# A change to a kernel

A Trainium2 kernel in raw Bass. Each change is traced through the code before it is run; then its result is given, and at the end why.

## The inputs

From the reference program:

~~~python
D_MODEL = 1024
BATCH = 1
SEQ = 256
DEPTH = 1
NSA_HEADS = 8
NSA_KV_HEADS = 2
NSA_GROUP = NSA_HEADS // NSA_KV_HEADS
NSA_HEAD_DIM = 128
CMP_BLOCK = 32
CMP_STRIDE = 16
CMP_HIDDEN = 256
SEL_BLOCK = 64
SEL_TOPK = 16
WINDOW = 512
NSA_Q_BLOCK = 64
MLA_HEADS = 8
MLA_Q_RANK = 384
MLA_KV_RANK = 256
MLA_NOPE_DIM = 128
MLA_ROPE_DIM = 64
MLA_QK_DIM = MLA_NOPE_DIM + MLA_ROPE_DIM
MLA_V_DIM = 128
MLA_Q_BLOCK = 128
D_FF = 2816
CONV_WIDTH = 3
ROPE_THETA = 10000.0
NORM_EPS = 1e-6
NEG_INF = -1e30
SEL_FORCE = 1e9
W_NSA_Q = NSA_HEADS * NSA_HEAD_DIM
W_NSA_KV = NSA_KV_HEADS * NSA_HEAD_DIM
IN_SPLITS = (W_NSA_Q,
             W_NSA_KV, W_NSA_KV,
             W_NSA_KV, W_NSA_KV,
             W_NSA_KV, W_NSA_KV,
             3 * NSA_HEADS,
             MLA_Q_RANK, MLA_KV_RANK,
             MLA_ROPE_DIM,
             2 * D_MODEL)
IN_WIDTH = sum(IN_SPLITS)
IN_OFFSETS = tuple(int(v) for v in np.cumsum(IN_SPLITS)[:-1])
DEPTH_2 = 2
N_ODD = DEPTH_2 // 2
def setup_inputs(seed=0):
    out = dict(first_inputs(seed))
    for name, value in second_inputs(seed + 1).items():
        if name != "x":
            out[name + "_2"] = value
    return out
def setup_inputs(seed=0):
    import zlib
    import numpy as np
    out = dict(_drawn_inputs(seed))
    spreads = {}
    factors = {'attn_norm': 7.677,
     'nsa_q_norm': 8.0,
     'nsa_kc_norm': 8.0,
     'nsa_ks_norm': 8.0,
     'nsa_kw_norm': 8.0,
     'cmp_k_pe': 3.802,
     'mla_cq_norm': 8.0,
     'mla_ckv_norm': 8.0,
     'mla_q_norm': 8.0,
     'mla_k_norm': 8.0,
     'b_conv': 39.477,
     'b_pw1_2': 52.765,
     'ln_b_2': 121.58,
     'b_pw2_2': 71.248,
     'ffn_norm': 8.0,
     'cmp_v_pe': 2.955,
     'norm_mix_pre_2': 11.499,
     'norm_mix_post_2': 27.969,
     'norm_ffn_pre_2': 13.598,
     'norm_ffn_post_2': 27.461,
     'b_dw_2': 34.159,
     'ln_g_2': 40.904,
     'b_forget_2': 8.0}
    for name, (base, spread) in spreads.items():
        noise = np.random.default_rng([zlib.crc32(name.encode()), seed]).standard_normal(out[name].shape)
        drawn = base * np.exp(spread * noise) if base else spread * noise
        out[name] = __import__('jax').numpy.asarray(drawn.astype(out[name].dtype))
    for name, factor in factors.items():
        out[name] = (out[name] * factor).astype(out[name].dtype)
    return out
~~~

## The kernel

This version passes the check below. Parts that the changes do not touch are left out, as marked.

~~~python
from contextlib import ExitStack
import numpy as np
import concourse.bass as bass
from concourse import mybir
F32 = mybir.dt.float32
F32R = mybir.dt.float32r
ACT = mybir.ActivationFunctionType
ALU = mybir.AluOpType
AX = mybir.AxisListType.X
D, S = 1024, 256
NF = 22
NEG = -1e30
EPS = 1e-6
def _param_table():
    names = [("attn_norm", 8), ("ffn_norm", 8), ("b_ada", 48), ("c", 8), ("nsa_q_norm", 1), ("nsa_kc_norm", 1),
             ("nsa_ks_norm", 1), ("nsa_kw_norm", 1), ("q_sw", 1), ("ks_sw", 1), ("kw_sw", 1),
             ("cmp_k_pe", 32), ("cmp_v_pe", 32), ("mla_cq_norm", 3), ("mla_ckv_norm", 2),
             ("mq_nope", 1), ("mk_nope", 1), ("mq_rope", 1), ("mk_rope", 1), ("mq_rsw", 1), ("mk_rsw", 1),
             ("w_conv", 132), ("b_conv", 44), ("mix_pre", 16), ("mix_post", 16), ("ffn_pre", 16), ("ffn_post", 16),
             ("short", 12), ("b_pw1", 16), ("w_dw", 248), ("b_dw", 8), ("ln_g", 8), ("ln_b", 8), ("b_pw2", 8),
             ("b_forget", 8)]
    at, out = 0, {}
# ... lines 23 to 26 left out
PT_, NPAR = _param_table()
CT_ = {}
NCON = 0
# ... lines 30 to 34 left out
UNITS = {
# ... lines 36 to 44 left out
RAW = {"ada", "ck1", "ck2", "cv1", "cv2"}
class Eng:
    def __init__(self, e, sem):
        self.e, self.sem, self.n, self.seen = e, sem, 0, {}
    def wait(self, *toks):
        for t in toks:
            if t is None:
                continue
            if isinstance(t, list):
                self.wait(*t)
                continue
            sem, v = t
            if self.seen.get(sem.name, 0) < v:
                self.seen[sem.name] = v
                self.e.wait_ge(sem, v)
    def op(self, fn, *after):
        self.wait(*after)
        self.n += 1
        fn(self.e).then_inc(self.sem, 1)
        return (self.sem, self.n)
    def raw(self, fn, *after):
        self.wait(*after)
        fn(self.e)
    def dma(self, fn, sem, n, *after):
        self.wait(*after)
        fn(self.e).then_inc(sem, 16)
        return (sem, 16 * n)
class Bank:
    def __init__(self, t):
        self.t, self.free = t, []
def build(nc, ins, out):
    ctx = ExitStack()
    cnt = [0]
    def sb(shape, dt=F32, c=None, name=None):
        cnt[0] += 1
        return (c or ctx).enter_context(nc.sbuf_tensor(name or f"t{cnt[0]}", shape, dt))
    def sem(n):
        return ctx.enter_context(nc.semaphore(n))
    P, A, V, G, Y = (Eng(e, sem(n)) for e, n in ((nc.tensor, "s_pe"), (nc.scalar, "s_act"), (nc.vector, "s_dve"),
                                                 (nc.gpsimd, "s_pool"), (nc.sync, "s_sp")))
    def now():
        return [(E.sem, E.n) for E in (P, A, V, G)]
# ... lines 87 to 89 left out
    X = sb([128, 8, 256], name="X")
    t_par = Y.dma(lambda e: e.dma_start(par[:], ins["par"]), s_in[0], 1)
    def pc(name, i=0, n=1):
        a = PT_[name][0]
        return par[:, a + i:a + i + n]
    ones = sb([128, 128], name="ones")
    t_ones = V.op(lambda e: e.memset(ones[:], 1.0))
    def cc(name, a=0, b=None):
        o, k = CT_[name]
        return con[:, o + a:o + (k if b is None else b)]
    NR, NS = 5, 2
    rawt = [sb([128, 2048], name=f"raw{i}") for i in range(NR)]
# ... lines 102 to 104 left out
    order = []
    def seq(name, a=0, b=None):
        for i in range(a, len(UNITS[name]) if b is None else b):
            order.append((name, i))
    for i in range(4):
        seq("ada", 4 + i, 5 + i), seq("ada", i, i + 1)
        if i == 1:
            seq("win", 0, 1)
    seq("win", 1, 2)
    for i in range(6):
        seq("win", 2 + i, 3 + i)
        if i % 2:
            seq("ada", 8 + i // 2, 9 + i // 2)
    for n, a in (("ck", 11), ("cv", 13)):
        for i in range(4):
            seq(n + "1", i, i + 1)
            if i % 2:
                seq("ada", a + i // 2, a + i // 2 + 1)
        seq(n + "2")
    for i in range(3):
        seq("win", 10 + i, 11 + i)
        if i:
            seq("ada", 14 + i, 15 + i)
    seq("win", 8, 10)
    seq("wg")
    seq("uq"), seq("ukv")
    for i in range(8):
        seq("win", 13 + i, 14 + i)
        if i < 3:
            seq("ada", 17 + i, 18 + i)
    seq("wo")
    for i in range(22):
        seq("up", i, i + 1)
        if 4 <= i < 8:
            seq("ada", 16 + i, 17 + i)
    seq("down")
    seq("win2"), seq("wf2"), seq("wout2"), seq("f0"), seq("g0")
    seq("pw1"), seq("pw2"), seq("f1"), seq("g1")
    off = {}
    for n, us in UNITS.items():
        o = 0
        for i, (nk, w) in enumerate(us):
            off[(n, i)] = (o, nk, w)
            o += 128 * nk * w
    raw_free = [[] for _ in range(NR)]
# ... lines 150 to 153 left out
    def push_dma():
        i = st["dma"]
        if i >= len(order) or (i >= NR and i - NR not in gone):
            return
        st["dma"] += 1
        o, nk, w = off[order[i]]
        r = i % NR
        src = ins[order[i][0]][o:o + 128 * nk * w].rearrange("(p f) -> p f", p=128)
        t = Y.dma(lambda e: e.dma_start(rawt[r][:, 0:nk * w], src), s_w[r], i // NR + 1, *raw_free[r])
        slots[i] = dict(r=r, nk=nk, w=w, t=t)
    def push_split():
# ... lines 165 to 185 left out
        u.update(s=s, tok=tok)
        gone.add(i)
        push_dma()
        push_dma()
    def take(name, ahead=2):
        i = st["next"]
        st["next"] += 1
        assert order[i][0] == name, (order[i], name)
        while st["split"] < st["dma"] and (
                st["split"] <= i or (st["nsplit"] - st["nrel"] < NS and st["split"] <= i + ahead)):
            push_split()
        u = slots[i]
        u["i"] = i
        return u
    def release(u, tok):
        if "s" in u:
            split_free[u["s"]] = [tok]
            st["nrel"] += 1
        else:
            raw_free[u["r"]] = [tok]
            gone.add(u["i"])
            push_dma()
            push_dma()
# ... lines 209 to 214 left out
    banks = [Bank(ctx.enter_context(nc.psum_tensor(f"ps{i}", [128, 512], F32))) for i in range(8)]
    gb, mb = banks[0:3], banks[3:8]
    rot = {"g": 0, "m": 0}
    def gbank():
        rot["g"] += 1
        return gb[rot["g"] % 3]
    def mbank():
        rot["m"] += 1
        return mb[rot["m"] % 4]
    PR = ((0, 0), (0, 1), (1, 0))
    class Act:
        def __init__(self, nch, c=None):
            self.h, self.l = sb([128, nch, 256], F32R, c), sb([128, nch, 256], F32R, c)
            self.tok = [None] * nch
            self.used = []
        def hl(self):
            return (self.h, self.l)
    def split_act(act, k, src, after, n=1):
        h = A.op(lambda e: e.activation(act.h[:, k:k + n, :], src, ACT.Copy), after, *act.used)
        l = V.op(lambda e: e.tensor_tensor(act.l[:, k:k + n, :], src, act.h[:, k:k + n, :].bitcast(F32), ALU.subtract),
                 h, after, *act.used)
        for j in range(n):
            act.tok[k + j] = [h, l]
        return l
    def mm_fm(u, act, bank, col, first=True, k0=0, start=True, stop=True, last=True):
        P.wait(*bank.free) if first else None
        w, nk = u["w"], u["nk"]
        wt = (hit[u["s"]], lot[u["s"]])
        t = None
        fold = not (start and stop)
        for m in range(2):
            for kt in range(nk):
                P.wait(act.tok[k0 + kt], u["tok"][kt >= u["half"]])
                for j, (a, b) in enumerate(PR):
                    f = kt == 0 and j == 0 and (start and (m == 0 or not fold))
                    z = kt == nk - 1 and j == 2 and stop
                    lhs = wt[a][:, kt * w + col + m * 128:kt * w + col + m * 128 + 128]
                    rhs = act.hl()[b][:, k0 + kt, :]
                    dst = bank.t[:, m * 256:(m + 1) * 256]
                    fn = (lambda e, dst=dst, lhs=lhs, rhs=rhs, f=f, z=z:
                          e.matmul(dst, lhs, rhs, start=f, stop=z, skip_group_check=fold))
                    if m == 1 and kt == nk - 1 and j == 2:
                        t = P.op(fn)
                    else:
                        P.raw(fn)
        return t
    def mm_tm(u, act, bank, col, width):
        P.wait(*bank.free)
        w, nk = u["w"], u["nk"]
        wt = (hit[u["s"]], lot[u["s"]])
        for t in range(2):
            for kt in range(nk):
                P.wait(act.tok[kt], u["tok"][kt >= u["half"]])
                for j, (a, b) in enumerate(PR):
                    lhs = act.hl()[b][:, kt, t * 128:(t + 1) * 128]
# ... lines 270 to 278 left out
    H = Act(8)
    tmpc = ExitStack()
    sqt = [sb([128, 512], name=f"sq{i}") for i in range(2)]
    sq_free = [[], []]
# ... lines 283 to 286 left out
    tm_free = [[] for _ in range(4)]
    def tmp():
        cntr["tmp"] += 1
        i = cntr["tmp"] % 4
        return i, tm[i], tm_free[i]
    def v2(t):
        return t.rearrange("p (k t) -> p k t", t=256)
# ... lines 294 to 297 left out
        def __init__(self, n):
            self.bank, self.n, self.i, self.t = banks[7], n, 0, None
        def add(self, src, after, k=2, square=True):
            if square:
                cntr["sq"] += 1
                s = cntr["sq"] % 2
                sq = v2(sqt[s][:])[:, 0:k, :]
                t = A.op(lambda e: e.activation(sq, src, ACT.Square), after, *sq_free[s])
            else:
                sq, t = src, after
            P.wait(t)
            if self.i == 0:
                P.wait(*self.bank.free)
            for j in range(k):
                f, z = self.i == 0, self.i == self.n - 1
                self.i += 1
                fn = (lambda e, j=j, f=f, z=z: e.matmul(self.bank.t[:, 0:256], ones[:], sq[:, j, :], start=f, stop=z))
                if j == k - 1:
                    self.t = P.op(fn)
                else:
                    P.raw(fn, )
            if square:
                sq_free[s] = [self.t]
            return self.t
    def rstd_from(ps_ap, dim, after, n=256, eps=0):
        cntr["rst"] += 1
        s = cntr["rst"] % 2
        r = rst[s][:, 0:n]
        t1 = A.op(lambda e: e.activation(r, ps_ap, ACT.Ln, bias=epst[:, eps:eps + 1], scale=1.0 / dim),
                  after, t_eps, *rst_free[s])
        t2 = A.op(lambda e: e.activation(r, r, ACT.Exp, scale=-0.5), t1)
        return s, r, t1, t2
    def stat_of(src, src_toks):
        st_ = Stat(8)
        for k in range(0, 8, 2):
            st_.add(src[:, k:k + 2, :], [src_toks[k], src_toks[k + 1]])
        return st_
    def rms_parts(src, src_toks, gain, add, st_):
# ... lines 336 to 338 left out
        def lo(k, i, t, a, h):
            if add is None:
                fn = lambda e: e.tensor_tensor(H.l[:, k, :], t[:, 0:256], H.h[:, k, :].bitcast(F32), ALU.subtract)
            else:
                fn = lambda e: e.scalar_tensor_tensor(out=H.l[:, k, :], in0=t[:, 0:256], scalar=add(k),
                                                      in1=H.h[:, k, :].bitcast(F32), op0=ALU.add, op1=ALU.subtract)
            l = V.op(fn, h, a, *H.used)
            H.tok[k] = [h, l]
            tm_free[i] = [l]
        def chunk(k):
            i, t, fr = tmp()
            a = V.op(lambda e: e.scalar_tensor_tensor(out=t[:, 0:256], in0=src[:, k, :], scalar=gain(k), in1=r,
                                                      op0=ALU.mult, op1=ALU.mult), t2, src_toks[k], g_tok[0], *fr)
            rst_free[s] = [a]
            if add is None:
                h = A.op(lambda e: e.activation(H.h[:, k, :], t[:, 0:256], ACT.Copy), a, *H.used)
            else:
                h = A.op(lambda e: e.activation(H.h[:, k, :], t[:, 0:256], ACT.Identity, bias=add(k)), a, *H.used)
            pend.append((k, i, t, a, h))
            if len(pend) > 2:
                lo(*pend.pop(0))
        def finish():
            while pend:
                lo(*pend.pop(0))
        return chunk, finish
    def rms_h(src, src_toks, gain, add=None, st_=None):
        chunk, finish = rms_parts(src, src_toks, gain, add, st_ or stat_of(src, src_toks))
        for k in range(8):
            chunk(k)
        finish()
    g_tok = [None]
    V.wait(t_par)
    A.wait(t_par)
    x_toks = [t_x] * 8
    cs = sb([128, 8], name="cs")
    mod = sb([128, 48], name="mod")
    gmod = sb([128, 16], name="gmod")
    ce = sb([128, 8], name="ce")
    a = A.op(lambda e: e.activation(ce[:], pc("c", 0, 8), ACT.Exp, scale=-1.0))
    a = V.op(lambda e: e.tensor_scalar(ce[:], ce[:], 1.0, None, ALU.add), a)
    a = V.op(lambda e: e.reciprocal(ce[:], ce[:]), a)
    t_cs = V.op(lambda e: e.tensor_tensor(cs[:], pc("c", 0, 8), ce[:], ALU.mult), a)
    mod_tok = [None] * 48
    later = []
    def flush():
        while later:
            later.pop(0)()
    def ada_on_pe(ui, x):
        u = take("ada", 0)
        r = rawt[u["r"]]
        b = mbank()
        P.wait(*b.free)
        P.wait(u["t"], t_cs)
        for kt in range(8):
            fn = lambda e: e.matmul(b.t[0:1, 0:256], cs[:, kt:kt + 1], r[:, kt * 256:kt * 256 + 256], start=kt == 0,
                                    stop=kt == 7)
            t = P.op(fn) if kt == 7 else P.raw(fn)
        release(u, t)
        c = A.op(lambda e: e.activation(x[0:1, 0:256], b.t[0:1, 0:256], ACT.Copy), t)
        b.free = [c]
        def turn():
            b = mbank()
            P.wait(*b.free)
            P.wait(c)
            P.raw(lambda e: e.matmul(b.t[:, 0:1], x[0:1, 0:128], ones[0:1, 0:1], start=True, stop=True))
            p = P.op(lambda e: e.matmul(b.t[:, 1:2], x[0:1, 128:256], ones[0:1, 0:1], start=True, stop=True))
            e_ = V.op(lambda e: e.tensor_tensor(mod[:, 2 * ui:2 * ui + 2], b.t[:, 0:2], pc("b_ada", 2 * ui, 2), ALU.add), p)
            b.free = [e_]
            mod_tok[2 * ui] = mod_tok[2 * ui + 1] = e_
        later.append(turn)
    def ada_unit(ui, ahead=2, own=None):
        u = take("ada", ahead)
        i, x, fr = tmp() if own is None else (None, own, [])
        r = rawt[u["r"]]
        V.wait(u["t"], t_cs, *fr)
        t = [None, None]
        for kt in range(8):
            o = x[:, (kt % 2) * 256:(kt % 2) * 256 + 256]
            w = r[:, kt * 256:kt * 256 + 256]
            c1 = cs[:, kt:kt + 1]
            if kt < 2:
                t[kt] = V.op(lambda e: e.tensor_scalar(o, w, c1, None, ALU.mult))
            else:
                t[kt % 2] = V.op(lambda e: e.scalar_tensor_tensor(out=o, in0=w, scalar=c1, in1=o, op0=ALU.mult,
                                                                  op1=ALU.add), t[kt % 2])
        release(u, t[1])
        def sums():
            b = mbank()
            P.wait(*b.free)
            P.wait(t)
            for m in range(2):
                for j in range(2):
                    fn = lambda e: e.matmul(b.t[:, m:m + 1], x[:, j * 256 + m * 128:j * 256 + m * 128 + 128],
                                            ones[:, 0:1], start=j == 0, stop=j == 1)
                    if m == 1 and j == 1:
                        p = P.op(fn)
                    else:
                        P.raw(fn)
            if own is None:
                tm_free[i] = [p]
            e_ = V.op(lambda e: e.tensor_tensor(mod[:, 2 * ui:2 * ui + 2], b.t[:, 0:2], pc("b_ada", 2 * ui, 2), ALU.add), p)
            b.free = [e_]
            mod_tok[2 * ui] = mod_tok[2 * ui + 1] = e_
        later.append(sums)
    def win_part(u, b, k0, k1):
        if k0 == 0:
            P.wait(*b.free)
        wt = (hit[u["s"]], lot[u["s"]])
        for kt in range(k0, k1):
            P.wait(H.tok[kt], u["tok"][kt >= u["half"]])
# ... lines 449 to 456 left out
    def tail(j):
        later.pop(0)()
        later.pop(0)()
        g_tok[0] = V.op(lambda e: e.scalar_tensor_tensor(
            out=gmod[:, 2 * j:2 * j + 2], in0=mod[:, 8 + 2 * j:10 + 2 * j], scalar=1.0, in1=pc("attn_norm", 2 * j, 2),
            op0=ALU.add, op1=ALU.mult), mod_tok[9 + 2 * j])
        A.wait(mod_tok[2 * j])
        chunk(2 * j)
        chunk(2 * j + 1)
        finish()
# ... lines 467 to 469 left out
    for j in range(4):
        ada_unit(4 + j, 0, sums[j][0])
        ada_on_pe(j, sums[j][1])
        if j == 0:
# ... lines 474 to 508 left out
    def make_tab(n, g, gs, c, s, *after):
        G.op(lambda e: e.tensor_scalar(tabs[n][0][:], cc(c), pc(g), None, ALU.mult), *after)
        tab_tok[n] = G.op(lambda e: e.tensor_scalar(tabs[n][1][:], cc(s), pc(gs), None, ALU.mult))
# ... lines 512 to 518 left out
    def bc2(t, n=2):
        return t.unsqueeze(1).to_broadcast([128, n, 256])
    def rope_pair(z, zs_ap, tab, dst, rr, toks):
        C, S_ = tabs[tab]
        n = z.shape[1]
        C, S_ = (C[:] if tab != "plain" else C), (S_[:] if tab != "plain" else S_)
# ... lines 525 to 535 left out
        tm_free[i] = [t4]
        tm_free[j] = [t3]
        return t2, t4
    def head_pair(bank, t, tab, dst, norm, done):
        i, zt, fr = tmp()
        zc = A.op(lambda e: e.activation(zt[:], bank.t[:], ACT.Copy), t, *fr)
        if norm:
            cntr["sq"] += 1
            s = cntr["sq"] % 2
            sq = sqt[s]
            tq = A.op(lambda e: e.activation(sq[:], bank.t[:], ACT.Square), t, *sq_free[s])
        bank.free = [zc] + ([tq] if norm else [])
        def second():
            rr = None
            pmb = mbank()
            ps = P.op(lambda e: e.matmul(pmb.t[:], cc("perm64"), zt[:], start=True, stop=True), zc, *pmb.free)
            if norm:
                smb = mbank()
                tp = P.op(lambda e: e.matmul(smb.t[:], ones[:], sq[:], start=True, stop=True), tq, *smb.free)
                sq_free[s] = [tp]
                ri, r, ta, tb = rstd_from(smb.t[:], 128, tp, 512)
                smb.free = [ta]
                rr = (v2(r), tb)
            t2, t4 = rope_pair(v2(zt[:]), v2(pmb.t[:]), tab, dst, rr, [ps, zc])
            pmb.free = [t2]
            tm_free[i] = [t4, ps]
            if norm:
                rst_free[ri] = [t4]
            done(t4)
        later.append(second)
    q_tok, k_tok, v_tok = [], {}, {}
    xc_tok = [None, None]
    t_xb = [None, None]
    def make_xb(kv, pe, tx):
        for g in range(2):
            for jj in range(2):
                src = xc[kv][:, g, 16 * jj:16 * jj + 240].rearrange("p (n r) -> p n r", r=16)
                dst = xb[kv][:, 16 * jj:16 * jj + 16, 15 * g:15 * g + 15].rearrange("p r n -> p n r")
                pb = pc(pe, 16 * jj, 16).unsqueeze(1).to_broadcast([128, 15, 16])
                t_xb[kv] = G.op(lambda e: e.tensor_tensor(dst, src, pb, ALU.add), tx)
    head_pair(b0, t0, "plain", xc[0][:], False, lambda t: make_xb(0, "cmp_k_pe", t))
    u = take("win")
    b = gbank()
    t = mm_fm(u, H, b, 0)
    release(u, t)
    for E in (V, A, P):
        E.wait(t_con)
    t_xcv = A.op(lambda e: e.activation(xc[1][:], v2(b.t[:]), ACT.Copy), t)
    b.free = [t_xcv]
    make_xb(1, "cmp_v_pe", t_xcv)
    flush()
    for i in range(6):
        u = take("win")
        b = gbank()
        t = mm_fm(u, H, b, 0)
        release(u, t)
        flush()
        if i < 4:
            head_pair(b, t, "q", q[:, 2 * i:2 * i + 2, :], True, lambda t: q_tok.extend([t, t]))
        else:
            n, dst = (("ks", ks), ("kw", kw))[i - 4]
            head_pair(b, t, n, dst[:], True, lambda t, n=n: k_tok.update({n: t}))
        if i % 2:
            ada_unit(8 + i // 2)
    flush()
    def sigmoid_mul(dst, z, e1, after):
        a = A.op(lambda e: e.activation(e1, z, ACT.Exp, scale=-1.0), after)
        a = V.op(lambda e: e.tensor_scalar(e1, e1, 1.0, None, ALU.add), a)
        a = V.op(lambda e: e.reciprocal(e1, e1), a)
        return V.op(lambda e: e.tensor_tensor(dst, z, e1, ALU.mult), a)
    t_kc = t_vc = None
    for kv, nm in enumerate(("ck", "cv")):
        b = gbank()
        P.wait(*b.free)
        P.wait(t_xb[kv])
        for ui in range(4):
            u = take(nm + "1")
            P.wait(u["t"])
            r = rawt[u["r"]]
            for j in range(8):
                jj = ui * 8 + j
                fn = lambda e: e.matmul(b.t[0:30, 0:256], xb[kv][:, jj, :], r[:, j * 256:j * 256 + 256],
                                        start=jj == 0, stop=jj == 31)
                if j == 7:
                    t = P.op(fn)
                else:
                    P.raw(fn)
            release(u, t)
            flush()
            if ui % 2:
                ada_unit(11 + 2 * kv + ui // 2)
        zrow = hrow[kv]
        b2_ = mbank()
        tz = A.op(lambda e: e.activation(zrow[:], b.t[0:30, 0:256], ACT.Copy), t)
        b.free = [tz]
        P.wait(tz, *b2_.free)
        P.raw(lambda e: e.transpose(b2_.t[:, 0:30], zrow[:, 0:128], cc("ident")[0:30, 0:30]))
        t = P.op(lambda e: e.transpose(b2_.t[:, 32:62], zrow[:, 128:256], cc("ident")[0:30, 0:30]))
        z = b2_.t[:, 0:64].rearrange("p (m n) -> p m n", n=32)[:, :, 0:30]
        th = sigmoid_mul(hid[2 * kv][:], z, hid[2 * kv + 1][:], t)
        b2_.free = [th]
        u = take(nm + "2")
        r = rawt[u["r"]]
        b = gbank()
        P.wait(*b.free)
        P.wait(u["t"], th)
        if kv == 0:
            P.raw(lambda e, r=r, b=b: e.matmul(b.t[:, 0:30], r[:, 0:128], hid[0][:, 0, :], start=True, stop=False))
            t = P.op(lambda e, r=r, b=b: e.matmul(b.t[:, 0:30], r[:, 128:256], hid[0][:, 1, :], start=False, stop=True))
            release(u, t)
            cntr["sq"] += 1
            s = cntr["sq"] % 2
            tq = A.op(lambda e, b=b, s=s: e.activation(sqt[s][:, 0:30], b.t[:, 0:30], ACT.Square), t, *sq_free[s])
            smb = mbank()
            tp = P.op(lambda e, s=s, smb=smb: e.matmul(smb.t[:, 0:30], ones[:], sqt[s][:, 0:30], start=True, stop=True),
                      tq, *smb.free)
            sq_free[s] = [tp]
            ri, r_, ta, tb = rstd_from(smb.t[:, 0:30], 128, tp, 30)
            smb.free = [ta]
# ... lines 655 to 676 left out
    CK = sb([128, 6, 256], c=cp)
# ... lines 678 to 685 left out
    for i in range(3):
        u = take("win")
        b = gbank()
        t = mm_fm(u, H, b, 0)
        release(u, t)
        tc = A.op(lambda e, b=b, i=i: e.activation(CK[:, 2 * i:2 * i + 2, :], v2(b.t[:]), ACT.Copy), t, *bar)
        b.free = [tc]
        ck_tok += [tc, tc]
        flush()
        if i:
            ada_unit(14 + i)
    def latent_norm(act, k0, n, gn, st_):
        ri, r, ta, tb = rstd_from(st_.bank.t[:, 0:256], 128 * n, st_.t)
        st_.bank.free = [ta]
        lat = []
        def lo(k, i, t, a, h):
            l = V.op(lambda e: e.tensor_tensor(act.l[:, k, :], t[:, 0:256], act.h[:, k, :].bitcast(F32), ALU.subtract),
                     h, a, *act.used)
            act.tok[k] = [h, l]
            tm_free[i] = [l]
        for k in range(n):
            i, t, fr = tmp()
            a = V.op(lambda e: e.scalar_tensor_tensor(out=t[:, 0:256], in0=CK[:, k0 + k, :], scalar=pc(gn, k), in1=r,
                                                      op0=ALU.mult, op1=ALU.mult), tb, *fr)
            h = A.op(lambda e: e.activation(act.h[:, k, :], t[:, 0:256], ACT.Copy), a, *act.used)
            lat.append((k, i, t, a, h))
            if len(lat) > 1:
                lo(*lat.pop(0))
        lo(*lat.pop(0))
        rst_free[ri] = [a]
    def latent_stat(k0, n):
        s_ = Stat(n)
        for k in range(n):
            s_.add(CK[:, k0 + k:k0 + k + 1, :], ck_tok[k0 + k], k=1)
        return s_
    for n, dst, act, k0, m, gn in (("vs", vs, cqn, 0, 3, "mla_cq_norm"), ("vw", vw, ckvn, 3, 2, "mla_ckv_norm")):
        u = take("win")
        b = gbank()
        t = mm_tm(u, H, b, 0, 256)
        release(u, t)
        v_tok[n] = A.op(lambda e: e.activation(dst[:], v2(b.t[:]), ACT.Copy), t)
        b.free = [v_tok[n]]
        latent_norm(act, k0, m, gn, latent_stat(k0, m))
        flush()
    u = take("wg")
# ... lines 731 to 743 left out
    CR = mqr
# ... lines 745 to 756 left out
        sq_free[s] = [tp]
        def second():
            ri, r, ta, tb = rstd_from(smb.t[:], 192, tp, 512)
            smb.free = [ta]
            tn = V.op(lambda e: e.scalar_tensor_tensor(out=nope, in0=nope, scalar=pc(gain), in1=v2(r),
                                                       op0=ALU.mult, op1=ALU.mult), tb, tq)
            tr = rope_part(v2(r), tb)
            rst_free[ri] = [tn, tr]
            return tn, tr
        return second
    pipe = []
    def staged(fn):
        pipe.append(fn)
        if len(pipe) > 1:
            pipe.pop(0)()
# ... lines 772 to 789 left out
        i, sqr, fr = tmp()
# ... lines 791 to 796 left out
        def rope_part(r, tb):
            V.op(lambda e: e.tensor_tensor(mqr[0:64, p_, :], mqr[0:64, p_, :], r[0:64, 0, :], ALU.mult), t4, tb)
            return V.op(lambda e: e.tensor_tensor(mqr[64:128, p_, :], mqr[64:128, p_, :], r[64:128, 1, :], ALU.mult))
        sec = mla_pair(mq[:, 2 * p_:2 * p_ + 2, :], nope_tok[2 * p_], sqr[:, 0:256], ("ones_lo", "ones_hi"), tsq,
                       "mq_nope", rope_part)
        tm_free[i] = [(P.sem, P.n)]
        def second():
            tn, tr = sec()
            for h in (2 * p_, 2 * p_ + 1):
                mq_tok[h], mqr_tok[h] = tn, tr
        return second
    def mk_pair(p_):
        def rope_part(r, tb):
            V.op(lambda e: e.tensor_tensor(mkr[0:64, 2 * p_, :], krb[0:64, :], r[0:64, 0, :], ALU.mult), t_krb, tb, t_mkr0)
            return V.op(lambda e: e.tensor_tensor(mkr[64:128, 2 * p_ + 1, :], krb[64:128, :], r[64:128, 1, :], ALU.mult))
        sec = mla_pair(mk[:, 2 * p_:2 * p_ + 2, :], knope_tok[p_], sqkr[:], ("ones_lo", "ones_lo"), t_sqkr,
                       "mk_nope", rope_part)
        def second():
            tn, tr = sec()
            for h in (2 * p_, 2 * p_ + 1):
                mk_tok[h], mkr_tok[h] = tn, tr
        return second
# ... lines 819 to 843 left out
    def soft_tiles(c, after):
        Pb[:] = [sb([128, 384], c=c) for _ in range(3)]
        PTb[:] = [sb([128, 384], c=c) for _ in range(2)]
        sm[:] = [sb([128, 8], c=c) for _ in range(3)]
        pb_free[:] = [list(after) for _ in range(3)]
        pt_free[:] = [list(after) for _ in range(2)]
    soft_tiles(cp2, after_cp)
    SB, TB, OB = [banks[3], banks[4]], [banks[5], banks[6]], banks[7]
    class Job:
        def __init__(self, lhs, rhs, deps, vals, vdep, scale, gate=None, mask=None, start=True, stop=True, cmp=0,
                     done=None):
            self.lhs, self.rhs, self.deps, self.vals, self.vdep = lhs, rhs, deps, vals, vdep
            self.scale, self.gate, self.mask, self.masktok = scale, gate, mask, None
            self.start, self.stop, self.cmp, self.done = start, stop, cmp, done
# ... lines 858 to 896 left out
    def stage_norm(j):
        if j.cmp:
            return
        p, s = Pb[j.n % 3], sm[j.n % 3]
        r = V.op(lambda e: e.reciprocal(s[:, 6:8], s[:, 4:6]), j.tx)
        if j.gate is not None:
            r = V.op(lambda e: e.tensor_tensor(s[:, 6:8], s[:, 6:8], j.gate, ALU.mult), r, t_gt)
        V.op(lambda e: e.tensor_scalar(p[:, 0:128], p[:, 0:128], s[:, 6:7], None, ALU.mult), r)
        j.tp = V.op(lambda e: e.tensor_scalar(p[:, 128:384], p[:, 128:384], s[:, 7:8], None, ALU.mult), r)
# ... lines 906 to 942 left out
    def run_jobs(jobs, fill, prep=None):
        for m, j in enumerate(jobs):
            j.m = m
        n = len(jobs)
        for i in range(-2, n + 1):
            if i + 2 < n:
                stage_scores(jobs[i + 2])
            if 0 <= i + 1 < n:
                stage_norm(jobs[i + 1])
            if 0 <= i < n:
                stage_turn(jobs[i])
            if i + 2 < n:
                stage_softmax(jobs[i + 2])
            if prep:
                prep(i + 4)
            if 0 <= i - 1:
                stage_pv(jobs[i - 1])
            if fill and i >= -1:
                f = fill.pop(0)
                if f:
                    f()
        while fill:
            f = fill.pop(0)
            if f:
                f()
# ... lines 968 to 974 left out
    def gate_unit(i):
        def f():
            u = take("win")
            b = gbank()
            t = mm_fm(u, H, b, 0)
            release(u, t)
            c = A.op(lambda e: e.activation(gates[:, 2 * i:2 * i + 2, :], v2(b.t[:]), ACT.Tanh, scale=0.5), t, *after_cp)
            b.free = [c]
            gate_tok[2 * i] = gate_tok[2 * i + 1] = c
            H.used = [t]
            flush()
            if i < 3:
                ada_unit(17 + i)
        return f
    cgate = [gate_unit(0), gate_unit(1)]
    b = SB[0]
    P.wait(*b.free)
    P.wait(t_kc, *q_tok)
    for t_ in range(2):
        for h in range(8):
            o = (t_ * 8 + h) * 15
            fn = lambda e, o=o, t_=t_, h=h: e.matmul(b.t[:, o:o + 15], q[:, h, t_ * 128:(t_ + 1) * 128],
# ... lines 997 to 1003 left out
    SC = 128.0 ** -0.5
    c4 = cs_[:].rearrange("p (t h) n -> p t h n", t=2)
    def cm(name):
        return cc(name).rearrange("p (t n) -> p t n", t=2).unsqueeze(2).to_broadcast([128, 2, 8, 15])
    def per(x):
        return x.unsqueeze(2).to_broadcast([128, 16, 15])
# ... lines 1010 to 1025 left out
    def nsa_done(h):
        def f(t):
            d = V.op(lambda e: e.scalar_tensor_tensor(out=gates[:, h, :], in0=gates[:, h, :], scalar=1.0,
                                                      in1=OB.t[:, 0:256], op0=ALU.add, op1=ALU.mult), t, gate_tok[h])
            OB.free = [d]
            ga_tok[h] = d
        return f
    comb_tok = [None] * 8
    def mla_done(h):
        def f(t):
            i, x, fr = tmp()
            d = V.op(lambda e: e.scalar_tensor_tensor(out=x[:, 0:256], in0=gates[:, 8 + h, :], scalar=1.0,
                                                      in1=OB.t[:, 0:256], op0=ALU.add, op1=ALU.mult), t,
                     gate_tok[8 + h], *fr)
            OB.free = [d]
            d = V.op(lambda e: e.tensor_tensor(x[:, 0:256], x[:, 0:256], gates[:, h, :], ALU.add), d, ga_tok[h])
            l = split_act(H, h, x[:, 0:256].unsqueeze(1), d)
            tm_free[i] = [l]
        return f
    fill = []
# ... lines 1046 to 1049 left out
    for h in range(8):
        g = h // 4
        for br, (kk, vv, kt_, vt_) in enumerate(((ks, vs, k_tok["ks"], v_tok["vs"]), (kw, vw, k_tok["kw"], v_tok["vw"]))):
            jobs.append(Job([q[:, h, :]], [kk[:, g, :]], [q_tok[h], kt_],
                            (vv[:, 0, g * 128:(g + 1) * 128], vv[:, 1, g * 128:(g + 1) * 128]), vt_, SC,
                            gate=gt4[:, :, h, 1 + br], start=br == 0, stop=False))
        jobs.append(Job(None, None, None, None, t_vc, SC, cmp=h + 1, start=False, stop=True, done=nsa_done(h)))
    for h in range(8):
        jobs.append(Job([mq[:, h, :], mqr[:, h // 2, :]], [mk[:, h, :], mkr[:, h, :]],
                        [mq_tok[h], mqr_tok[2 * (h // 2)], mqr_tok[2 * (h // 2) + 1], mk_tok[h], mkr_tok[h]],
                        (mv[:, 0, h * 128:(h + 1) * 128], mv[:, 1, h * 128:(h + 1) * 128]), mv_tok, 192.0 ** -0.5,
                        done=mla_done(h)))
    run_jobs(jobs, fill)
    def resid(name, act, gate, nk3=False, bias=None):
        toks = [None] * 8
        st_ = Stat(8)
        for c_ in range(4):
            b = gbank()
            for g3 in range(3 if nk3 else 1):
                u = take(name)
                t = mm_fm(u, act, b, 0, first=g3 == 0, k0=8 * g3, start=g3 == 0, stop=(g3 == 2 or not nk3))
                release(u, t)
            if c_:
                st_.add(X[:, 2 * c_ - 2:2 * c_, :], toks[2 * c_ - 1])
            for m in range(2):
                k = 2 * c_ + m
                toks[k] = V.op(lambda e, b=b, m=m, k=k: e.scalar_tensor_tensor(
                    out=X[:, k, :], in0=b.t[:, m * 256:(m + 1) * 256], scalar=gate(k), in1=X[:, k, :],
                    op0=ALU.mult, op1=ALU.add), t)
            b.free = [toks[2 * c_ + 1]]
        st_.add(X[:, 6:8, :], toks[7])
        act.used = [t]
        return toks, st_
    V.wait(*mod_tok[0:40])
    t_hg = V.op(lambda e: e.tensor_scalar(mod[:, 16:24], mod[:, 16:24], 0.5, None, ALU.mult))
    V.wait(t_hg)
    x_toks, x_st = resid("wo", H, lambda k: mod[:, 16 + k:17 + k])
    bar = now()
    cp2.close()
    ph.close()
    uw, uw_free, gls = [], [], []
    def ffn_tiles(after):
        c = ExitStack()
        gls[:] = [Act(NF, c)]
        gls[0].used = list(after)
        uw[:] = [sb([128, 2, 256], c=c) for _ in range(3)]
        uw_free[:] = [list(after) for _ in range(3)]
        return c
    def ffn_up(name, conv):
        pend = []
        def late_hi(q):
            q["h"] = A.op(lambda e: e.activation(gls[0].h[:, q["c"], :], q["x"][:, 0:256], ACT.Copy), q["m"], *gls[0].used)
        def late_lo(q):
            l = V.op(lambda e: e.tensor_tensor(gls[0].l[:, q["c"], :], q["x"][:, 0:256],
                                               gls[0].h[:, q["c"], :].bitcast(F32), ALU.subtract), q["h"], q["m"],
                     *gls[0].used)
            gls[0].tok[q["c"]] = [q["h"], l]
            tm_free[q["i"]] = [l]
        def silu_mul(q):
            w = q["w"]
            a2 = A.op(lambda e: e.activation(w[:, 1, :], w[:, 1, :], ACT.Silu), q["a"])
            q["m"] = V.op(lambda e: e.tensor_tensor(q["x"][:, 0:256], w[:, 0, :], w[:, 1, :], ALU.mult), a2, q["a"],
                          *q["fr"])
            uw_free[q["wi"]] = [q["m"]]
        for c_ in range(NF):
            u = take(name)
            b = gbank()
            t = mm_fm(u, H, b, 0)
            release(u, t)
# ... lines 1119 to 1121 left out
            i, x, fr = tmp()
            q = dict(c=c_, i=i, x=x, fr=fr, wi=wi, w=w)
            p = pend.pop(0) if pend else None
            if conv:
                if p:
                    silu_mul(p)
                a = [None, None]
                for m in range(2):
                    a[m] = A.op(lambda e: e.activation(w[:, m, :], z[:, m, :], ACT.Identity, bias=pc("b_conv", 2 * c_ + m),
                                                       scale=pc("w_conv", (2 * c_ + m) * 3 + 2)), t, *uw_free[wi])
                t_id = a[1]
# ... lines 1133 to 1143 left out
            else:
                if p:
                    late_hi(p)
                a2 = A.op(lambda e: e.activation(w[:, 0, :], z[:, 0, :], ACT.Silu), t, *uw_free[wi])
                if p:
                    late_lo(p)
                q["m"] = V.op(lambda e: e.tensor_tensor(x[:, 0:256], w[:, 0, :], z[:, 1, :], ALU.mult), a2, *fr)
                uw_free[wi] = [q["m"]]
                b.free = [q["m"]]
            pend.append(q)
            if conv:
                flush()
                if 4 <= c_ < 8:
                    ada_unit(16 + c_)
        p = pend.pop(0)
        if conv:
            silu_mul(p)
        late_hi(p)
        late_lo(p)
        H.used = [t]
    g_tok[0] = V.op(lambda e: e.scalar_tensor_tensor(out=gmod[:, 8:16], in0=mod[:, 32:40], scalar=1.0,
                                                     in1=pc("ffn_norm", 0, 8), op0=ALU.add, op1=ALU.mult))
    rms_h(X, x_toks, lambda k: gmod[:, 8 + k:9 + k], lambda k: mod[:, 24 + k:25 + k], st_=x_st)
    fc = ffn_tiles(bar)
    ffn_up("up", True)
    x_toks, x_st = resid("down", gls[0], lambda k: mod[:, 40 + k:41 + k], nk3=True)
    fc.close()
    bar = now()
    Mt = sb([128, 8, 256])
    m_free = [bar]
    def project_m(name, act, nk3=False, bias=None):
        st_ = Stat(8)
        pend = []
        for c_ in range(4):
            b = gbank()
            for g3 in range(3 if nk3 else 1):
                u = take(name)
                t = mm_fm(u, act, b, 0, first=g3 == 0, k0=8 * g3, start=g3 == 0, stop=(g3 == 2 or not nk3))
                release(u, t)
            if bias is None:
                tc = A.op(lambda e, b=b, c_=c_: e.activation(Mt[:, 2 * c_:2 * c_ + 2, :], v2(b.t[:]), ACT.Copy), t, *m_free[0])
            else:
                for m in range(2):
                    tc = A.op(lambda e, b=b, c_=c_, m=m: e.activation(
                        Mt[:, 2 * c_ + m, :], b.t[:, m * 256:(m + 1) * 256], ACT.Identity, bias=bias(2 * c_ + m)), t,
                        *m_free[0])
            b.free = [tc]
# ... lines 1191 to 1195 left out
        st_.add(Mt[:, 2 * k:2 * k + 2, :], tk)
        act.used = [t]
        return st_
    def post(st_, gain, stat=True):
# ... lines 1200 to 1218 left out
    def add(k, a):
        V.op(lambda e: e.tensor_tensor(X[:, k, :], X[:, k, :], Mt[:, k, :], ALU.add), a)
# ... lines 1221 to 1288 left out
    H.used = [t]
# ... lines 1290 to 1326 left out
    def fox_done(p_):
        def f(t):
            i, x, fr = tmp()
            d = A.op(lambda e: e.activation(x[:, 0:256], OB.t[:, 0:256], ACT.Copy), t, *fr)
            OB.free = [d]
            l = split_act(yc, 4 + p_, x[:, 0:256].unsqueeze(1), d)
            tm_free[i] = [l]
        return f
# ... lines 1335 to 1340 left out
    def prep(h):
        if 0 <= h < 8:
            mh_free[h % 3] = [jobs[h - 3].tm] if h >= 3 else []
            _, jobs[h].masktok = fox_mask(h)
# ... lines 1345 to 1348 left out
    x_toks, x_st = post(st_, lambda k: pc("mix_post", k))
# ... lines 1350 to 1357 left out
    x_toks, x_st = post(st_, lambda k: pc("ffn_post", k))
    ph = ExitStack()
    rms_h(X, x_toks, lambda k: pc("mix_pre", 8 + k), st_=x_st)
    U = sb([128, 8, 286], c=ph)
    Cv = sb([128, 8, 256], c=ph)
    mu = sb([128, 256], c=ph)
    NPE = 10
# ... lines 1365 to 1370 left out
    def taps_pe(c_):
        b = mbank()
        P.wait(*b.free)
        P.wait(dg_tok[c_], du_tok[c_])
        for k in range(NPE):
            fn = lambda e: e.matmul(b.t[:, 0:256], dg[(c_ % 2) * NPE + k][:], U[:, c_, k:k + 256], start=k == 0,
                                    stop=k == NPE - 1)
            if k == NPE - 1:
                ct_tok[c_] = P.op(fn)
            else:
                P.raw(fn)
        return b
    def conv_end(c_, b):
        cv = Cv[:, c_, :]
        cv_tok[c_] = V.op(lambda e: e.tensor_tensor(cv, cv, b.t[:, 0:256], ALU.add), chain[c_], ct_tok[c_])
        b.free = [cv_tok[c_]]
    for c_ in range(8):
# ... lines 1388 to 1391 left out
        i, x, fr = tmp()
# ... lines 1393 to 1398 left out
        tm_free[i] = [d]
# ... lines 1400 to 1406 left out
        cv = Cv[:, c_, :]
# ... lines 1408 to 1422 left out
        tm_free[j] = [chain[c_]]
# ... lines 1424 to 1427 left out
    H.used = [t]
# ... lines 1429 to 1441 left out
    def ln_lo(k, i, x, a, h):
        l = V.op(lambda e: e.tensor_tensor(H.l[:, k, :], x[:, 0:256], H.h[:, k, :].bitcast(F32), ALU.subtract), h, a)
        H.tok[k] = [h, l]
        tm_free[i] = [l]
    for k in range(8):
        i, x, fr = tmp()
# ... lines 1448 to 1457 left out
    x_toks, x_st = post(st_, lambda k: pc("mix_post", 8 + k))
# ... lines 1459 to 1466 left out
    x_toks, x_st = post(st_, lambda k: pc("ffn_post", 8 + k), False)
# ... lines 1468 to 1475 left out
def _cols(v):
    return np.asarray(v).reshape(-1, 128).T
def _units(w, ks, cols):
    parts = []
    kt = w.reshape(-1, 128, w.shape[1])
    for c in cols:
        for k in ks:
            parts.append(kt[k[0]:k[1]][:, :, c].transpose(1, 0, 2).reshape(-1))
    return np.concatenate(parts)
# ... lines 1485 to 1487 left out
    def put(n, a):
        o, k = CT_[n]
        c[:, o:o + k] = a
# ... lines 1491 to 1518 left out
_OFFS = np.cumsum([0, 1024, 256, 256, 256, 256, 256, 256, 24, 384, 256, 64, 2048])
# ... lines 1520 to 1523 left out
    def put(n, a):
        o, k = PT_[n]
        par[:, o:o + k] = a
# ... lines 1527 to 1557 left out
    def blocks(a, n, w=256):
        return [np.arange(a + w * j, a + w * (j + 1)) for j in r(n)]
    o = _OFFS
    win = i["w_in"][0]
# ... lines 1562 to 1577 left out
    def pairs(n, f):
        return [np.concatenate([np.arange(128 * c, 128 * c + 128), np.arange(f + 128 * c, f + 128 * c + 128)]) for c in r(n)]
# ... lines 1580 to 1591 left out
def kernel(**inputs):
    import concourse.bacc as _bacc
    from concourse.bass_utils import run_bass_kernel_spmd as _run
    arrays = _layout(inputs)
    nc = _bacc.Bacc("TRN2", target_bir_lowering=False, num_devices=1)
    ins = {n: nc.dram_tensor(n, a.shape, F32, kind="ExternalInput").ap() for n, a in arrays.items()}
    out = nc.dram_tensor("out", (128, 2048), F32, kind="ExternalOutput").ap()
    build(nc, ins, out)
    r = _run(nc, [arrays], core_ids=[0])
    y = r.results[0]["out"]
    return np.ascontiguousarray(y.reshape(128, 8, 256).transpose(2, 1, 0).reshape(1, 256, 1024))
~~~

## The check

Each version is built for the chip and then run in the instruction-level simulator with its race detector on. The run must end, and the outputs must be finite and agree with the reference within bounds. A version can fail by a data race, a semaphore race, a deadlock, NaN or inf, wrong values, a read of memory that it has not written, or a refusal by the build. The simulator fills memory that was never written with NaN and refuses most reads of bytes that still belong to an earlier tile. The race detector takes semaphore waits and drains, with what follows from them, as order. Queue order serves between TensorE's matmuls and transposes, except in the row-tile case below; on another engine it does not order a compute instruction's write after an earlier compute instruction's read, whatever the distance. It also counts as data races, when nothing orders them, two engines on one PSUM bank and 32-partition quadrant, reads included; two matmuls from different row tiles of one tiling mode into one bank and quadrant; and two Pool instructions in which different Q7 cores both read or both write the same 16 partitions, the cores being counted from each operand's start partition. A wait on an engine's compute instruction covers its earlier compute instructions. Most reads of SBUF or PSUM bytes last written under another tensor's name are refused, padding included.

## Change 1, to the kernel above

~~~diff
--- before.py
+++ after.py
@@ -113,31 +113,18 @@
     seq("win", 1, 2)
     for i in range(6):
         seq("win", 2 + i, 3 + i)
-        if i % 2:
-            seq("ada", 8 + i // 2, 9 + i // 2)
-    for n, a in (("ck", 11), ("cv", 13)):
-        for i in range(4):
-            seq(n + "1", i, i + 1)
-            if i % 2:
-                seq("ada", a + i // 2, a + i // 2 + 1)
-        seq(n + "2")
-    for i in range(3):
-        seq("win", 10 + i, 11 + i)
-        if i:
-            seq("ada", 14 + i, 15 + i)
-    seq("win", 8, 10)
+    seq("ck1"), seq("ck2"), seq("cv1"), seq("cv2")
+    seq("win", 10, 13), seq("win", 8, 10)
     seq("wg")
     seq("uq"), seq("ukv")
     for i in range(8):
         seq("win", 13 + i, 14 + i)
-        if i < 3:
-            seq("ada", 17 + i, 18 + i)
-    seq("wo")
-    for i in range(22):
-        seq("up", i, i + 1)
-        if 4 <= i < 8:
-            seq("ada", 16 + i, 17 + i)
-    seq("down")
+        seq("ada", 8 + i, 9 + i)
+    for i in range(4):
+        seq("wo", i, i + 1), seq("ada", 16 + i, 17 + i)
+    seq("up")
+    for i in range(4):
+        seq("down", 3 * i, 3 * i + 2), seq("ada", 20 + i, 21 + i), seq("down", 3 * i + 2, 3 * i + 3)
     seq("win2"), seq("wf2"), seq("wout2"), seq("f0"), seq("g0")
     seq("pw1"), seq("pw2"), seq("f1"), seq("g1")
     off = {}
@@ -383,10 +370,11 @@
     def flush():
         while later:
             later.pop(0)()
-    def ada_on_pe(ui, x):
-        u = take("ada", 0)
+    def ada_on_pe(ui, own=None, fr0=None):
+        u = take("ada", 0 if fr0 is None else 2)
+        i, x, fr = tmp() if own is None else (None, own, fr0 or [])
         r = rawt[u["r"]]
-        b = mbank()
+        b = gbank()
         P.wait(*b.free)
         P.wait(u["t"], t_cs)
         for kt in range(8):
@@ -394,21 +382,25 @@
                                     stop=kt == 7)
             t = P.op(fn) if kt == 7 else P.raw(fn)
         release(u, t)
-        c = A.op(lambda e: e.activation(x[0:1, 0:256], b.t[0:1, 0:256], ACT.Copy), t)
+        c = A.op(lambda e: e.activation(x[0:1, 0:256], b.t[0:1, 0:256], ACT.Copy), t, *fr)
         b.free = [c]
         def turn():
-            b = mbank()
+            b = gbank()
             P.wait(*b.free)
             P.wait(c)
             P.raw(lambda e: e.matmul(b.t[:, 0:1], x[0:1, 0:128], ones[0:1, 0:1], start=True, stop=True))
             p = P.op(lambda e: e.matmul(b.t[:, 1:2], x[0:1, 128:256], ones[0:1, 0:1], start=True, stop=True))
+            if own is None:
+                tm_free[i] = [p]
+            elif fr0 is not None:
+                fr0[:] = [p]
             e_ = V.op(lambda e: e.tensor_tensor(mod[:, 2 * ui:2 * ui + 2], b.t[:, 0:2], pc("b_ada", 2 * ui, 2), ALU.add), p)
             b.free = [e_]
             mod_tok[2 * ui] = mod_tok[2 * ui + 1] = e_
         later.append(turn)
-    def ada_unit(ui, ahead=2, own=None):
+    def ada_unit(ui, ahead=2, own=None, fr0=None):
         u = take("ada", ahead)
-        i, x, fr = tmp() if own is None else (None, own, [])
+        i, x, fr = tmp() if own is None else (None, own, fr0 or [])
         r = rawt[u["r"]]
         V.wait(u["t"], t_cs, *fr)
         t = [None, None]
@@ -423,7 +415,7 @@
                                                                   op1=ALU.add), t[kt % 2])
         release(u, t[1])
         def sums():
-            b = mbank()
+            b = gbank()
             P.wait(*b.free)
             P.wait(t)
             for m in range(2):
@@ -436,6 +428,8 @@
                         P.raw(fn)
             if own is None:
                 tm_free[i] = [p]
+            elif fr0 is not None:
+                fr0[:] = [p]
             e_ = V.op(lambda e: e.tensor_tensor(mod[:, 2 * ui:2 * ui + 2], b.t[:, 0:2], pc("b_ada", 2 * ui, 2), ALU.add), p)
             b.free = [e_]
             mod_tok[2 * ui] = mod_tok[2 * ui + 1] = e_
@@ -595,8 +589,6 @@
         else:
             n, dst = (("ks", ks), ("kw", kw))[i - 4]
             head_pair(b, t, n, dst[:], True, lambda t, n=n: k_tok.update({n: t}))
-        if i % 2:
-            ada_unit(8 + i // 2)
     flush()
     def sigmoid_mul(dst, z, e1, after):
         a = A.op(lambda e: e.activation(e1, z, ACT.Exp, scale=-1.0), after)
@@ -622,8 +614,6 @@
                     P.raw(fn)
             release(u, t)
             flush()
-            if ui % 2:
-                ada_unit(11 + 2 * kv + ui // 2)
         zrow = hrow[kv]
         b2_ = mbank()
         tz = A.op(lambda e: e.activation(zrow[:], b.t[0:30, 0:256], ACT.Copy), t)
@@ -692,8 +682,6 @@
         b.free = [tc]
         ck_tok += [tc, tc]
         flush()
-        if i:
-            ada_unit(14 + i)
     def latent_norm(act, k0, n, gn, st_):
         ri, r, ta, tb = rstd_from(st_.bank.t[:, 0:256], 128 * n, st_.t)
         st_.bank.free = [ta]
@@ -983,8 +971,7 @@
             gate_tok[2 * i] = gate_tok[2 * i + 1] = c
             H.used = [t]
             flush()
-            if i < 3:
-                ada_unit(17 + i)
+            ada_on_pe(8 + i, sqt[i % 2], sq_free[i % 2])
         return f
     cgate = [gate_unit(0), gate_unit(1)]
     b = SB[0]
@@ -1060,7 +1047,7 @@
                         (mv[:, 0, h * 128:(h + 1) * 128], mv[:, 1, h * 128:(h + 1) * 128]), mv_tok, 192.0 ** -0.5,
                         done=mla_done(h)))
     run_jobs(jobs, fill)
-    def resid(name, act, gate, nk3=False, bias=None):
+    def resid(name, act, gate, ada0, nk3=False):
         toks = [None] * 8
         st_ = Stat(8)
         for c_ in range(4):
@@ -1069,21 +1056,28 @@
                 u = take(name)
                 t = mm_fm(u, act, b, 0, first=g3 == 0, k0=8 * g3, start=g3 == 0, stop=(g3 == 2 or not nk3))
                 release(u, t)
+                if g3 == 1 or not nk3:
+                    flush()
+                    ada_unit(ada0 + c_)
+            if nk3:
+                flush()
             if c_:
                 st_.add(X[:, 2 * c_ - 2:2 * c_, :], toks[2 * c_ - 1])
             for m in range(2):
                 k = 2 * c_ + m
                 toks[k] = V.op(lambda e, b=b, m=m, k=k: e.scalar_tensor_tensor(
                     out=X[:, k, :], in0=b.t[:, m * 256:(m + 1) * 256], scalar=gate(k), in1=X[:, k, :],
-                    op0=ALU.mult, op1=ALU.add), t)
+                    op0=ALU.mult, op1=ALU.add), t, mod_tok[40 + k] if nk3 else None)
             b.free = [toks[2 * c_ + 1]]
         st_.add(X[:, 6:8, :], toks[7])
+        flush()
         act.used = [t]
         return toks, st_
-    V.wait(*mod_tok[0:40])
+    flush()
+    V.wait(*mod_tok[0:32])
     t_hg = V.op(lambda e: e.tensor_scalar(mod[:, 16:24], mod[:, 16:24], 0.5, None, ALU.mult))
     V.wait(t_hg)
-    x_toks, x_st = resid("wo", H, lambda k: mod[:, 16 + k:17 + k])
+    x_toks, x_st = resid("wo", H, lambda k: mod[:, 16 + k:17 + k], 16)
     bar = now()
     cp2.close()
     ph.close()
@@ -1151,22 +1145,20 @@
                 uw_free[wi] = [q["m"]]
                 b.free = [q["m"]]
             pend.append(q)
-            if conv:
-                flush()
-                if 4 <= c_ < 8:
-                    ada_unit(16 + c_)
         p = pend.pop(0)
         if conv:
             silu_mul(p)
         late_hi(p)
         late_lo(p)
         H.used = [t]
+    A.wait(*mod_tok[0:40])
+    V.wait(*mod_tok[0:40])
     g_tok[0] = V.op(lambda e: e.scalar_tensor_tensor(out=gmod[:, 8:16], in0=mod[:, 32:40], scalar=1.0,
                                                      in1=pc("ffn_norm", 0, 8), op0=ALU.add, op1=ALU.mult))
     rms_h(X, x_toks, lambda k: gmod[:, 8 + k:9 + k], lambda k: mod[:, 24 + k:25 + k], st_=x_st)
     fc = ffn_tiles(bar)
     ffn_up("up", True)
-    x_toks, x_st = resid("down", gls[0], lambda k: mod[:, 40 + k:41 + k], nk3=True)
+    x_toks, x_st = resid("down", gls[0], lambda k: mod[:, 40 + k:41 + k], 20, nk3=True)
     fc.close()
     bar = now()
     Mt = sb([128, 8, 256])
~~~

### Trace

1. The diff, in its order.
- `order`: ada units 8 to 23 move. Units 8..15 follow win 13..20, 16..19 follow wo 0..3, and 20..23 sit between down 3i+1 and 3i+2.
- `ada_on_pe`: defaults are added for `own`/`fr0`, `tmp()` is optional, `take` looks ahead 2 when `fr0` is given, both `mbank()` calls become `gbank()`, the copy waits on `*fr`, and free lists are set in `turn`.
- `ada_unit`: gains `fr0`; `sums` goes from `mbank()` to `gbank()`.
- Three `ada_unit` calls are removed: after head pairs, in the ck/cv loop and in the CK loop.
- `gate_unit`: all eight units call `ada_on_pe(8 + i, sqt[i % 2], sq_free[i % 2])`.
- `resid`: `ada0` is added, with ada units and flushes inside and a wait on `mod_tok[40 + k]`.
- Before wo: a flush and a wait on `mod_tok[0:32]`. `ffn_up` loses its ada calls. A and V wait on `mod_tok[0:40]` before `gmod[:, 8:16]`.

2. Does `take` meet the right names? Gate i takes win 13+i, then ada 8+i, which matches. In wo, c_=0 takes wo 0 and ada 16; c_=3 takes wo 3 and ada 19. In down, c_=0 takes down 0, down 1, ada 20, down 2; c_=3 takes down 9, 10, ada 23, 11. The list has the same sequence. Total ada: 8+8+4+4 = 24 units, 48 columns of `mod`. The assert `order[i][0] == name` holds.

3. Can the raw ring starve? A raw unit becomes gone in `release`, which calls `push_dma()` twice. A split unit becomes gone in `push_split`. With an untaken ada unit at the head, two later units may be split early, and the ring of five still holds index i, because everything up to i-5 is gone. `push_split` is partly left out, so its handling of raw units is not checked. Nothing printed blocks.

4. Are the `mod` columns ready at each read? Unit ui writes 2ui and 2ui+1. The wo gate reads 16..23 from units 8..11. The added `flush()` issues the last turn, unit 15, and `V.wait(*mod_tok[0:32])` covers it. Columns 32..39 come from 16..19, whose last sums is issued by the flush at the end of `resid`, before `V.wait(*mod_tok[0:40])`. Scalar reads the bias columns 24..31 after `A.wait(*mod_tok[0:40])`. In down, c_=0 issues unit 20 at g3=1 and flushes after g3=2, so `mod_tok[40]` and `mod_tok[41]` are set before the update waits on them. At c_=3, unit 23 gives 46 and 47. Closed.

5. Is `sqt` safe as the gate row? Gate 0 copies into `sqt[0]` after `sq_free[0]`. Gate 1's `flush()` runs turn 0, whose `fr0[:] = [p]` changes the same list, and gate 2 waits on that p. Could a square rebind `sq_free[s]` between copy and turn? Every MLA Job is built with `mq_tok[h]` and `mk_tok[h]`, so the MLA pairs are finished before `run_jobs`. The first later `Stat.add` with squares is in `resid`, after the added flush. The compressed-branch lines around `cgate` are left out. From the printed lines this holds.

6. Is scratch safe in `resid`? `ada_unit` takes a `tmp()` slot whose free token is set only in `sums`. Between the two no other `tmp()` is printed, against four slots. The products stay valid; `P.wait(t)` covers both halves.

7. Are the PSUM banks safe in `resid`? For down, c_=0 holds bank B through three units, and the flush at g3=1 finds `later` empty. The sums use B+1 after the group stops. c_=1 uses B+2 and its sums use B, whose `b.free` is `toks[1]`. For wo, each sums comes after the `stop` of the current group and in the next bank. `Stat` stays on `banks[7]`. Closed.

8. Are they safe in the gates? Three banks rotate: the gate product sets `b.free = [c]` before the flush, the turn sets `[e_]`, and the row product sets `[c]`. Nothing stays open. Jobs use banks 3 to 7.

9. The changed allocator also serves startup, where the diff leaves the calls alone: `ada_unit(4 + j, 0, sums[j][0])` and `ada_on_pe(j, sums[j][1])`. Is a `gb` bank held open there? `order` takes win 0 after ada 5 and ada 1, that is at j=1, with units 6, 2, 7, 3 still to come. `win_part(u, b, k0, k1)` multiplies only chunks k0..k1, waits on `b.free` only `if k0 == 0`, and waits on `H.tok[kt]`, which `tail(j)` produces two chunks at a time. So win 0's product is built in parts between tails, in the bank later given to `head_pair(b0, ...)`. The allocation of `b0` and the part calls are in the omitted lines. Were `b0` in the `mbank` rotation, the former version would have reused it: one row product per j plus two calls per tail, over four banks. That points to `gbank()`, as every other win product uses.

10. Count by hand, with `b0` taken at j=1. Row products of j=0 and j=1 are rot 1 and 2, and `b0` is rot 3, `gb[0]`. `tail(0)` pops sums and turn: rot 4 and 5. `win_part` adds chunks 0 and 1 to `gb[0]`. At j=2, `ada_on_pe(2)` is rot 6, `gb[0]` again, while win 0 has six chunks to go. Its `b0.free` holds only old tokens, so nothing stops it. With another placement of the tails, two calls per tail still come round to the open bank within two tails.

11. What happens in the bank? `e.matmul(b.t[0:1, 0:256], ..., start=kt == 0, ...)` overwrites row 0 and clears bits; a `sums` or `turn` landing there writes columns with `start` on all 128 partitions. The Trainium skill's PSUM page states that a first matmul clears the bits of the whole 2 KiB bank over the quadrants it writes, so the open group's next matmul overwrites its partial sum, with no error. Chunks already added are lost for the compressed key input, `xc[0]`.

12. Would a race be met first? TensorE writes are in queue order here. The copy `c` or the add `e_` reads the bank; a following part waits on `H.tok[kt]`, tokens of scalar and vector operations issued later if its tail comes after, and such a wait covers the earlier read. With a part issued after the row product but for an earlier tail, that cover would be missing and a bank race would appear. The omitted order decides; finite wrong sums are the likelier result.

13. Weighing. Order, columns, row buffers and the `resid` banks close. The open matter is startup: three allocations per j from a three-bank rotation that very likely contains a bank under partial accumulation. The omitted startup lines leave room for a pass if all parts come after the tails. The forecast is wrong values, with a bank race as the second possibility.

Verdict before the run: it gives wrong values (chance of passing: 36 in 100).

### Result

The version passed the check.

## Why change 1 passed

A near version failed with a data race:

~~~text
RaceCondition: Single-core race (core 0)
WRITE(tm0) without proper synchronization with prior op READ(tm0) which is PE instruction #1757, but this WRITE is only synchronized with PE instructions through #1756.
Prior Instruction I-3587 :  PE Matmult out=[dt.float32@ps2_set:[[512, 128], [1, 1]]] in=[dt.float32@ones_set:[[128, 1], [1, 1]], dt.float32@tm0_set:[[512, 1], [1, 128]]] start_tensor_calc=True stop_tensor_calc=True tile_size=(32, 128) tile_position=(0, 0) 
[cut]
~~~

From that version to this one:

~~~diff
--- before.py
+++ after.py
@@ -371,7 +371,7 @@
         while later:
             later.pop(0)()
-    def ada_on_pe(ui, own=None):
-        u = take("ada", 2 if own is None else 0)
-        i, x, fr = tmp() if own is None else (None, own, [])
+    def ada_on_pe(ui, own=None, fr0=None):
+        u = take("ada", 0 if fr0 is None else 2)
+        i, x, fr = tmp() if own is None else (None, own, fr0 or [])
         r = rawt[u["r"]]
         b = gbank()
@@ -393,11 +393,13 @@
             if own is None:
                 tm_free[i] = [p]
+            elif fr0 is not None:
+                fr0[:] = [p]
             e_ = V.op(lambda e: e.tensor_tensor(mod[:, 2 * ui:2 * ui + 2], b.t[:, 0:2], pc("b_ada", 2 * ui, 2), ALU.add), p)
             b.free = [e_]
             mod_tok[2 * ui] = mod_tok[2 * ui + 1] = e_
         later.append(turn)
-    def ada_unit(ui, ahead=2, own=None):
+    def ada_unit(ui, ahead=2, own=None, fr0=None):
         u = take("ada", ahead)
-        i, x, fr = tmp() if own is None else (None, own, [])
+        i, x, fr = tmp() if own is None else (None, own, fr0 or [])
         r = rawt[u["r"]]
         V.wait(u["t"], t_cs, *fr)
@@ -427,4 +429,6 @@
             if own is None:
                 tm_free[i] = [p]
+            elif fr0 is not None:
+                fr0[:] = [p]
             e_ = V.op(lambda e: e.tensor_tensor(mod[:, 2 * ui:2 * ui + 2], b.t[:, 0:2], pc("b_ada", 2 * ui, 2), ALU.add), p)
             b.free = [e_]
@@ -968,5 +972,5 @@
             H.used = [t]
             flush()
-            ada_on_pe(8 + i)
+            ada_on_pe(8 + i, sqt[i % 2], sq_free[i % 2])
         return f
     cgate = [gate_unit(0), gate_unit(1)]
~~~

The most fragile new access is the gate row: `ada_on_pe` copies it into scratch, but its readers in `turn` are issued only at the next gate's `flush()`, or, for the last gate, at the `flush()` after `run_jobs`. The call `ada_on_pe(8 + i, sqt[i % 2], sq_free[i % 2])` keeps it right. The row leaves the four-slot `tmp()` rotation, and `fr0[:] = [p]` records the last reader in the same list that the copy two gates later waits on. The intervening gate has already flushed that turn. Of the printed calls, the squares of `latent_stat` come before the gates, and the next squares of `Stat.add` come in `resid`, after the flush that follows `run_jobs`.

The near version called `ada_on_pe(8 + i)`, so the row sat in a `tmp()` slot, whose `tm_free[i] = [p]` is set only inside the delayed turn. Its message shows a TensorE matmul with `ones` and one partition of `tm0`, the form of a turn's matmul, still reading while a write to `tm0` is ordered only through #1756, not #1757. The writer is cut off. Likely another `tmp()` user, such as `mla_done`, reached the slot while the row was pending, without the turn's token. The rule comes from the checker and message: a write on another engine needs a wait that covers the read.

The startup banks also passed, but the lines placing `b0` are not printed.

On a chip. No chip run of this version is shown, and a pass in the simulator leaves that open.

The trace in hindsight. Step 10 went wrong, and step 9 rested on an assumption. "That points to `gbank()`" assumed `b0` had to be in one of two rotations, then "with `b0` taken at j=1" assumed its position and the placing of the parts. The printed code allowed another reading: `mbank()` uses `mb[rot["m"] % 4]`, so neither rotation reaches `banks[7]`, and `win_part(u, b, k0, k1)` does not say when its parts run. Excluding `mbank` therefore never proved a three-bank collision. Step 11 states the PSUM rule rightly, but it applies only if that guess holds. Steps 12 and 13 built the forecast on the guess, and step 13 called it "very likely"; the supported conclusion was an unresolved startup, against a list of closed checks.

The run shows no harmful overlap, without telling which placement prevents it. Step 5 did close the gate row by the right lines, `sqt` and `fr0[:] = [p]`, but never asked why `tmp()` was avoided there, and step 13 did not rank it as the riskiest access.

To carry over. When a helper defers the reads of its scratch to a later flush, check that no rotation that other code advances meanwhile comes back to the buffer before the deferred reader's token is set, and that this token reaches the next writer's wait list. A bank collision should not be forecast from an assumed allocator when the allocation is not printed.
